# A change to a kernel

A Trainium2 kernel in raw Bass. Each change is traced through the code before it is run; then its result is given, and at the end why.

## The inputs

From the reference program:

~~~python
D_MODEL = 1024
BATCH = 1
SEQ = 256
DEPTH = 2
A_HEADS = 4
A_KEY_DIM = 128
A_VAL_DIM = 128
A_KEY_WIDTH = A_HEADS * A_KEY_DIM
A_WIDTH = A_HEADS * A_VAL_DIM
HGRN_CHUNK = 64
B_WIDTH = D_MODEL - A_WIDTH
B_BLOCKS = 8
B_BLOCK_DIM = B_WIDTH // B_BLOCKS
B_CONV = 4
RG_C = 8.0
C_HEADS = 16
C_HEAD_DIM = D_MODEL // C_HEADS
Q_BLOCK = 128
D_FF = 2816
FFN_CONV = 3
EPS = 1e-6
N_EVEN = (DEPTH + 1) // 2
N_ODD = DEPTH // 2
EVEN_SIZES = (A_KEY_WIDTH, A_KEY_WIDTH, A_WIDTH, A_WIDTH, B_WIDTH, B_WIDTH)
EVEN_IN = sum(EVEN_SIZES)
ODD_SIZES = (D_MODEL, D_MODEL, D_MODEL, C_HEADS)
ODD_IN = sum(ODD_SIZES)
N_MIXERS = 2
N_EVEN_2 = (DEPTH + 1) // 2
N_ODD_2 = DEPTH // 2
MLA_HEADS = 16
QK_NOPE = 64
QK_ROPE = 32
V_DIM = 64
Q_LORA = 384
KV_LORA = 256
MLA_IN = Q_LORA + KV_LORA + QK_ROPE
ROPE_THETA = 10000.0
NEG_INF = -1e30
S5_GROUP = 16
S5_GROUPS = D_MODEL // S5_GROUP
S5_STATE = 64
DT_MIN = 0.001
DT_MAX = 0.1
N_EXPERTS = 8
TOP_K = 2
D_FF_EXPERT = 3584
def setup_inputs(seed=0):
    out = dict(first_inputs(seed))
    for name, value in second_inputs(seed + 1).items():
        if name != "x":
            out[name + "_2"] = value
    return out
def setup_inputs(seed=0):
    import zlib
    import numpy as np
    out = dict(_drawn_inputs(seed))
    spreads = {}
    factors = {'hgrn_lb_logits': 4.924,
     'rg_ba': 8.0,
     'rg_bx': 8.0,
     'ffn_conv_b': 3.364,
     'mix_norm_2': 2.893,
     'mla_q_norm_2': 8.0,
     'mla_kv_norm_2': 5.224,
     's5_lambda_re_2': 64.0,
     's5_lambda_im_2': 26.824,
     's5_log_dt_2': 39.2,
     's5_b_re_2': 59.384,
     's5_b_im_2': 50.248,
     's5_c_re_2': 29.936,
     's5_c_im_2': 51.24,
     'ffn_norm_2': 3.825}
    for name, (base, spread) in spreads.items():
        noise = np.random.default_rng([zlib.crc32(name.encode()), seed]).standard_normal(out[name].shape)
        drawn = base * np.exp(spread * noise) if base else spread * noise
        out[name] = __import__('jax').numpy.asarray(drawn.astype(out[name].dtype))
    for name, factor in factors.items():
        out[name] = (out[name] * factor).astype(out[name].dtype)
    return out
~~~

## The kernel

This version passes the check below. Parts that the changes do not touch are left out, as marked.

~~~python
from contextlib import ExitStack
import numpy as np
import concourse.bass as bass
from concourse import mybir
P = 128
T = 256
D = 1024
KD = D // P
HEADS = 16
HD = D // HEADS
ROPE = 32
EPS = 1e-6
# ... lines 13 to 20 left out
EXPERTS = 8
# ... lines 22 to 30 left out
UP, DOWN = 2 * D, D
RING = 4
PLACES = 2 * RING
# ... lines 34 to 41 stand in the diff
F32 = mybir.dt.float32
ALU = mybir.AluOpType
ACT = mybir.ActivationFunctionType
AX = mybir.AxisListType
TURN_A = 6.28125
TURN_B = float(np.float32(np.floor((2 * np.pi - TURN_A) * 2.0**21) / 2.0**21))
TURN_C = float(np.float32(2 * np.pi - TURN_A - TURN_B))
INV_TURN = float(np.float32(1 / (2 * np.pi)))
# ... lines 50 to 58 left out
def phase_units(name):
# ... lines 60 to 65 left out
    if name == "mla_uv":
        return [2 * D]
# ... lines 68 to 117 left out
CST = {}
_t = 0
for _name, _c in [("ident", P), ("mask", P), ("rot", P), ("chunk", T), ("time", T), ("iota8", 8), ("before", P), ("pair", PAIRS)]:
# ... lines 121 to 123 left out
class Order:
    def __init__(self, eng, sem):
        self.eng, self.sem, self.n = eng, sem, 0
    def mark(self, instruction):
        instruction.then_inc(self.sem, 1)
        self.n += 1
        return self.n
    def wait(self, n=None):
        self.eng.wait_ge(self.sem, self.n if n is None else n)
def build_program(nc, a):
    ctx = ExitStack()
    with ctx:
# ... lines 136 to 145 left out
        proj = sb("proj", [P, 20, T])
        vtok = sb("vtok", [P, 2, D])
# ... lines 148 to 157 left out
        stat = sb("stat", [P, HEADS, 9])
        tiny = sb("tiny", [P, 24, 8])
        idx = sb("idx", [P, 2, 8], mybir.dt.uint32)
# ... lines 161 to 167 stand in the diff
        rot = cst[:, CST["rot"]:CST["rot"] + P]
        chunk_mask = cst[:, CST["chunk"]:CST["chunk"] + T]
        time_row = cst[:, CST["time"]:CST["time"] + T]
        before = cst[:, CST["before"]:CST["before"] + P]
# ... lines 172 to 175 left out
        def part(start, tiles=1):
            return scr[:, start * T:(start + tiles) * T]
        ps = ctx.enter_context(nc.psum_tensor("ps", [P, 8, 512], F32))
# ... lines 179 to 196 left out
        def y_sum(d):
            return ps[:, d // 5, d % 5 * CAP:d % 5 * CAP + CAP]
        def pair(f, k):
            return ps[:, 4 + f % 2 * 2 + k, 0:T]
        def gate_up(f, k):
            return ps[:, 4 + f % 2, k * CAP:(k + 1) * CAP]
# ... lines 203 to 238 left out
        at = {n: sem("at_" + n) for n in (
# ... lines 240 to 248 left out
        combined, first_copied = sem("combined"), sem("first_copied")
        moe_loaded = [sem(f"moe_loaded{i}") for i in range(PLACES)]
        moe_free = sem("moe_free")
# ... lines 252 to 258 stand in the diff
        st = part(24, 6)
        vt = vtok[0:CHUNK].rearrange("p a (b n) -> p (a b) n", n=P)
        kt = yT[0:CHUNK].rearrange("p a (b n) -> p (a b) n", n=P)
        sc = proj[0:CHUNK, 4:8].rearrange("p a n -> p (a n)")
        xc = part(30, 4).rearrange("p (a n) -> p a n", a=4)
        rm = part(34, 4).rearrange("p (a n) -> p a n", a=4)
        ra, gr_, gi_ = proj[:, 8:12], mixT[:, 4:8], sq[:, 4:8]
        gbuf, vbuf, hid = ([part(4 * k + i) for i in range(4)] for k in range(3))
        gnorm, vnorm = ([part(24 + 2 * k + i) for i in range(2)] for k in range(2))
        UNITS = FF_TILES // FT_UNIT
        x_half = [[hT[:, 4 * i:4 * i + 4, g * P:(g + 1) * P] for i in range(2)] for g in range(2)]
        x_sum = [vtok[:, i // 2, i % 2 * 512:i % 2 * 512 + 512].rearrange("p (c n) -> p c n", c=4)
# ... lines 271 to 281 left out
        raw = [part(4 + 2 * k, 2).rearrange("p (f n) -> p f n", f=2) for k in range(2)]
        scaled2 = [part(24 + 2 * k, 2).rearrange("p (f n) -> p f n", f=2) for k in range(2)]
        acted2 = [part(2 * i, 2).rearrange("p (f n) -> p f n", f=2) for i in range(2)]
        hid2 = [part(8 + 2 * i, 2).rearrange("p (f n) -> p f n", f=2) for i in range(2)]
        def mid(k, n):
            return sq[:, 4 * k + n, 0:P]
        vals2 = part(28, 2).rearrange("p (f n) -> p f n", f=2)
# ... lines 289 to 295 left out
        mraw = part(0, 6).rearrange("p (a n) -> p a n", a=6)
        mnorm = part(6, 5).rearrange("p (a n) -> p a n", a=5)
        qpe_raw = part(12, 4).rearrange("p (a n) -> p a n", a=4)
        kpe, cos, sin, ang, turns, red, mag_ = (part(i) for i in (16, 17, 18, 19, 20, 21, 11))
        mask3 = part(22, 2)[:, 0:3 * P]
        posf = scr[0:1, 24 * T:25 * T]
        onesrow = scr[0:1, 25 * T:25 * T + P]
        tmp = part(30, 2).rearrange("p (a n) -> p a n", a=2)
        pbuf, pTs = ([scr[:, (at_ + 3 * i) * P:(at_ + 3 * i + 3) * P] for i in range(4)]
                     for at_ in (2 * 26, 2 * 32))
        halves = [part(i, 2).rearrange("p (a n) -> p a n", a=4)
                  for i in (*range(0, 12, 2), *range(20, 34, 2))]
        sv = halves[0]
        ss, scs, sA, sB, sC, sD = (halves[1 + 2 * i:3 + 2 * i] for i in range(6))
# ... lines 310 to 316 stand in the diff
        ysum = part(26, 3)[:, 0:KD * CAP].rearrange("p (a n) -> p a n", a=KD)
        posm = part(24)[:, 0:2 * 8].rearrange("p (g n) -> p g n", g=2)
        sel = part(25)[:, 0:2 * 8].rearrange("p (g n) -> p g n", g=2)
        mixd = [part(32)[:, 0:P], part(32)[:, P:2 * P]]
        s5p = part(34, 3).rearrange("p (a n) -> p a n", a=24)
        k0T = part(37).rearrange("p (q n) -> p q n", q=KD)
        abar = mixT[:].rearrange("p a n -> p (a n)").rearrange("p (r t c) -> p r t c", r=2, t=S5_TILES)
        aT = proj[:, 8:16].rearrange("p a n -> p (a n)").rearrange("p (r q n) -> p r q n", r=2, q=KD)
        caT = part(12, 8).rearrange("p (r q n) -> p r q n", r=2, q=KD)
        xin = yT[:].rearrange("p a n -> p (a n)").rearrange("p (g d) -> p g d", g=2)
        spare = [part(20, 4), part(28, 4)]
# ... lines 328 to 330 left out
        bT = vtok[:].rearrange("p r (q n) -> p r q n", n=P)
        cT = yT[:].rearrange("p a n -> p (a n)").rearrange("p (r q n) -> p r q n", r=2, q=KD)
        DT, LA, ANG, TRN, RED, MAG, SIN, ABS, COS, AR, AI, DEN, GR, GI, PHI, S1, AFULL, MAG2, PHI2 = range(19)
        (LMAX, LD0, LD1, LD2, LSUM, LREC, LB, OML, SPA, SPE, SPL, SPM, SP4, SP8, LG0, LG1, MX0, MX1,
         IX0, IX1, CB0, CB1, GA, GB) = range(24)
        scale_of = {"fox": 1.0, "mla": float(np.float32((HD + ROPE) ** -0.5))}
        at0 = {"fox": 0, "mla": HEADS}
        mix_at = {"fox": KD, "mla": 2 * KD}
        mix0 = {"even_out": 0, "odd_out": KD, "mla_o": 2 * KD}
        tile_slots = [(len(LOADED) - SLOTS + h // 2) % SLOTS for h in range(PLACES)]
# ... lines 341 to 353 stand in the diff
        def _(sp):
            for g in range(2):
                sp.dma_start(xin[:, g], a["x"][g]).then_inc(x_loaded[g], 16)
# ... lines 357 to 362 left out
            for name in STREAM:
                sizes, u0, w = phase_units(name), UNIT0[name], a["w_" + name]
                def load(u, unit, name=name, sizes=sizes, w=w, u0=u0):
                    sp.wait_ge(slot_free, unit + u0 + 1)
                    sp.dma_start(slots[(u0 + u) % SLOTS][:, 0:sizes[u]],
                                 w[bass.ds(unit, 1), :, 0:sizes[u]].rearrange("o p n -> p (o n)")
                                 ).then_inc(slot_loaded[(u0 + u) % SLOTS], 16)
                fours = len(sizes) // SLOTS if name in FFN and name != "ffn2" else 0
                if fours:
                    with sp.Fori(0, fours) as i:
                        for u in range(SLOTS):
                            load(u, i * SLOTS + u)
                for u in range(fours * SLOTS, len(sizes)):
                    if name == "even_in" and u == 0:
                        continue
                    load(u, u)
# ... lines 379 to 388 left out
            def load_tile(h, unit):
                sp.dma_start(places[h], a["w_moe"][bass.ds(unit, 1), :, :].rearrange(
# ... lines 391 to 394 left out
            for h in range(RING):
                sp.wait_ge(moe_free, RING + h + 1)
                load_tile(h, TILES - RING + h)
            with sp.Fori(2, TILES // RING - 1) as i:
                for h in range(RING):
                    sp.wait_ge(moe_free, i * RING + h + 1)
                    load_tile(RING + h, i * RING + h)
            for g in range(2):
                sp.wait_ge(out_taken, 2 * (g + 1))
                sp.dma_start(a["out"][g], proj[:, 0:8].rearrange("p a n -> p (a n)")[
                    :, g * D:(g + 1) * D]).then_inc(out_stored, 16)
            sp.wait_ge(out_stored, 32)
        @block.gpsimd
        def _(pool):
            pool.memset(ones[:, :], 1.0).then_inc(cleared, 1)
            pool.memset(xbp[:, :, 0:3], 0.0).then_inc(cleared, 1)
# ... lines 411 to 418 stand in the diff
            pool.wait_ge(hg["scopied"], 2)
            pool.affine_select(out=sc, in_=sc, pattern=[[0, 16], [1, CHUNK]], base=0,
                               channel_multiplier=-1, compare_op=ALU.is_ge, fill=0.0
                               ).then_inc(hg["masked"], 1)
            pool.wait_ge(mix_ready, KD)
# ... lines 424 to 445 stand in the diff
            for n in range(4):
                pool.indirect_dma_start(
                    out=returned[n], out_offset=None, in_=rows_out,
                    in_offset=bass.IndirectOffsetOnAxis(ap=back_row[:, n:n + 1], axis=0)
# ... lines 450 to 452 left out
        def _(act):
            own = Order(act, act_own)
            def squares(name, src, ready, first, at_=0):
                for c in range(dict(NORMS)[name]):
                    act.wait_ge(ready, first + c + 1)
                    act.activation(sq[:, at_ + c], src[:, c], ACT.Square).then_inc(sq_ready, 1)
# ... lines 459 to 560 left out
            def attention(kind):
                n0 = at0[kind]
                p0 = n0 // 2
                def exponents(h):
# ... lines 565 to 567 left out
                    act.activation(pbuf[h % 4][:, 0:P], ps[:, 4 + h % 4, 0:P], ACT.Exp,
                                   bias=stat[:, h, 3:4], scale=scale_of[kind],
                                   accum_out=stat[:, h, 5:6])
                    act.activation(pbuf[h % 4][:, P:3 * P], ps[:, 4 + h % 4, P:3 * P], ACT.Exp,
                                   bias=stat[:, h, 4:5], scale=scale_of[kind],
# ... lines 573 to 600 left out
            def take_values(n0, scale=None):
                for i in range(4):
                    act.wait_ge(at["vtile"], n0 + i + 1)
                    half, g = divmod(i, 2)
                    act.activation(vtok[:, g, half * 512:half * 512 + 512], ps[:, 2 * g + half, :],
                                   ACT.Copy, scale=1.0 if scale is None else scale[:, g:g + 1]
                                   ).then_inc(at["vtaken"], 1)
            def fox():
# ... lines 609 to 614 left out
                own.wait()
                own.mark(act.activation(fa, fa, ACT.Exp, scale=-1.0))
                own.wait()
# ... lines 618 to 683 left out
            def s5_parameters(k):
# ... lines 685 to 691 left out
                own.wait()
                act.activation(s5p[:, COS], s5p[:, ABS], ACT.Sin, scale=-1.0,
                               bias=float(np.pi / 2)).then_inc(s5["trig"], 1)
            def mla():
# ... lines 696 to 702 left out
                own.wait()
# ... lines 704 to 720 left out
            def s5_mixer():
# ... lines 722 to 729 left out
                def sincos(q):
# ... lines 731 to 734 left out
                    own.wait()
                    act.activation(scs[q % 2], scs[q % 2], ACT.Sin, scale=-TWO_PI_SAFE,
                                   bias=float(np.pi / 2)).then_inc(s5["sincos"], 1)
# ... lines 738 to 772 left out
            def take_tokens(half):
                act.wait_ge(mo["hturned"], half + 1)
                for g in range(2):
# ... lines 776 to 778 left out
                    if half == 0:
                        own.wait()
                        own.mark(act.activation(col[:, 26 + g:27 + g], col[:, 24 + g:25 + g], ACT.Copy,
                                                bias=EPS, scale=1.0 / D))
                    own.wait()
                if half:
                    for g in range(2):
                        act.activation(col[:, g:g + 1], col[:, 24 + g:25 + g], ACT.Sqrt,
                                       bias=col[:, 26 + g:27 + g], scale=1.0 / D).then_inc(rt["root"], 1)
# ... lines 788 to 797 left out
            def experts():
# ... lines 799 to 811 left out
                with act.Else():
                    experts_gathered()
                    act.activation(stat[:, 0, 0:1], ones[:, 0:1], ACT.Sqrt)
                    act.wait_ge(moe_free, RING + EXPERTS * FE_TILES)
# ... lines 816 to 818 left out
                    act.wait_ge(mo["ystored"], 16 * (EXPERTS - 1))
# ... lines 820 to 831 left out
            def final_norm():
                for g in range(2):
                    for half in range(2):
# ... lines 835 to 839 left out
                        own.wait()
# ... lines 841 to 843 left out
                    own.wait()
                    act.activation(col[:, 4 + g:5 + g], col[:, 25 + 2 * g:26 + 2 * g], ACT.Sqrt,
                                   bias=col[:, 28 + g:29 + g], scale=1.0 / D).then_inc(fin["root"], 1)
            act.wait_ge(cleared, 1)
            own.mark(act.activation(stat[:, 0, 0:1], ones[:, 0:1], ACT.Sqrt))
            for g in range(2):
# ... lines 850 to 852 left out
                own.wait()
                act.activation(col[:, g:g + 1], col[:, 24 + g:25 + g], ACT.Sqrt, bias=EPS,
                               scale=1.0 / D).then_inc(lead_act, 1)
# ... lines 856 to 860 left out
            own.wait()
            own.mark(act.activation(tiny[:, SPE, 0:4], tiny[:, SPA, 0:4], ACT.Exp, scale=-1.0))
            own.wait()
# ... lines 864 to 885 left out
        def _(pe):
# ... lines 887 to 920 left out
            def linear(phase, src, ready, first, some=None, ring=WORK, bank0=4):
                tiles, k = LINEAR[phase]
                per = UNIT_TILES if k == KD else tiles
                for i in some or range(tiles):
# ... lines 925 to 936 left out
                    if i % per == per - 1 or i == tiles - 1:
                        pe.wait_ge(tile_ready, n + 1)
                        pe.sem_inc(slot_free, 1)
# ... lines 940 to 950 left out
            def feed_forward(phase):
# ... lines 952 to 1000 left out
                pe.sem_inc(slot_free, 1)
            def dense_seven(phase):
# ... lines 1003 to 1071 left out
                pe.sem_inc(slot_free, 1)
            def hgrn_rglru():
                tiles = LINEAR["even_in"][0]
                def project(i):
# ... lines 1076 to 1089 left out
                    if i % UNIT_TILES == UNIT_TILES - 1 or i == tiles - 1:
                        pe.wait_ge(tile_ready, i + 1)
                        pe.sem_inc(slot_free, 1)
# ... lines 1093 to 1183 left out
            def attention(kind, products):
# ... lines 1185 to 1207 left out
                def output(p):
                    pe.wait_ge(at["eventaken"], p0 + p + 1)
                    pe.wait_ge(at["oddtaken"], p0 + p + 1)
                    if p >= 2:
                        pe.wait_ge(mix_ready, mix_at[kind] + p - 1)
# ... lines 1213 to 1219 left out
                pe.wait_ge(at["vtaken"], 4 if kind == "fox" else 8)
# ... lines 1221 to 1239 left out
            def values(phase, src, k, n0):
                units = len(phase_units(phase))
                for half in range(2):
# ... lines 1243 to 1251 left out
                    if units == 2 or half == 1:
                        pe.wait_ge(at["vtile"], n0 + 2 * half + 2)
                        pe.sem_inc(slot_free, 1)
# ... lines 1255 to 1315 left out
            def s5_mixer():
# ... lines 1317 to 1350 left out
                def glu(i, chunks):
# ... lines 1352 to 1363 left out
                    if chunks[-1] == KD - 1:
                        m.then_inc(tile_ready, 1)
                        if i % UNIT_TILES == UNIT_TILES - 1 or i == 2 * KD - 1:
                            pe.wait_ge(tile_ready, n + 1)
                            pe.sem_inc(slot_free, 1)
                pe.wait_ge(s5["bbar"], 2)
                for n in range(16):
                    r, q = divmod(n, 8)
                    m = pe.transpose(ps[:, 4 + n // 4, (n % 4) * P:(n % 4 + 1) * P],
                                     bbar[:, r, 4 * q:4 * q + 4, :].rearrange("p t c -> p (t c)"),
                                     ident)
# ... lines 1375 to 1386 left out
                for n in range(16):
# ... lines 1388 to 1390 left out
                    m = pe.transpose(ps[:, 4 + n // 4, (n % 4) * P:(n % 4 + 1) * P],
                                     abar[:, r, 4 * q:4 * q + 4, :].rearrange("p t c -> p (t c)"),
                                     ident)
# ... lines 1394 to 1418 left out
            def turn_tokens(c):
# ... lines 1420 to 1422 left out
                for g in range(2):
                    m = pe.transpose(turned_chunk(g, c), xT[:, c, g * P:(g + 1) * P], ident)
# ... lines 1425 to 1431 left out
            def router():
# ... lines 1433 to 1443 left out
                for c in range(KD):
                    m = pe.matmul(ps[:, 6 + c // 4, c % 4 * P:c % 4 * P + P],
                                  v("final_norm", c).to_broadcast([P, P]), ident, start=True, stop=True,
# ... lines 1447 to 1449 left out
            def experts_dense():
                pe.sem_inc(mo["gathered"], 2 * EXPERTS)
                pe.wait_ge(rt["comb"], 2)
                pe.wait_ge(fin["rowtaken"], 2)
                for e in range(EXPERTS):
                    for g in range(2):
                        m = pe.matmul(acc(e)[:, g * P:(g + 1) * P],
                                      tiny[:, CB0 + g, e:e + 1].to_broadcast([P, P]), ident,
# ... lines 1458 to 1462 left out
                for c in range(KD):
                    for g in range(2):
                        m = pe.matmul(ps[:, 4 + c // 2, c % 2 * T + g * P:c % 2 * T + (g + 1) * P],
                                      vtok[:, g, c * P:(c + 1) * P], mixd[g], start=True, stop=True,
# ... lines 1467 to 1470 left out
                for b in range(4):
                    pe.matmul(ps[:, b, 0:1], ident, mask[:, 0:1], start=True, stop=False,
                              skip_group_check=True)
                def expert(e, first=False, last=False):
                    def place(f):
                        if first and f < RING or last and f >= FE_TILES - RING:
                            return f % RING
                        return RING + f % RING
                    def up(f):
                        if first and f < RING:
                            pe.wait_ge(moe_loaded[f], 16)
                        elif last and f >= FE_TILES - RING:
                            pe.wait_ge(moe_loaded[f % RING], 32)
                        else:
                            pe.wait_ge(moe_loaded[RING + f % RING], e * (16 * GROUPS) + 16 * (f // RING))
# ... lines 1486 to 1508 left out
                pe.wait_ge(moe_free, RING + EXPERTS * FE_TILES)
                pe.sem_inc(acc_ready, KD)
                pe.wait_ge(x_ready, X_VERSION["mf"] * KD)
                for c in range(KD):
                    for g in range(2):
                        m = pe.transpose(out_chunk(g, c), xT[:, c, g * P:(g + 1) * P], ident)
# ... lines 1515 to 1541 stand in the diff
                    for d in range(KD):
                        m = pe.transpose(ps[0:CAP, bank0 + d // 4, d % 4 * P:d % 4 * P + P],
                                         ysum[:, d], ident)
                        if d % 4 == 3:
                            m.then_inc(mo["yturned"], 1)
                def turn_place():
                    pe.wait_ge(mo["weighted"], 2)
                    for g in range(2):
                        m = pe.transpose(ps[0:CAP, 2, g * P:(g + 1) * P], weighted[:, g], ident)
# ... lines 1551 to 1555 left out
                def up(j, place, loads, inputs=None):
                    pe.wait_ge(moe_loaded[place], loads)
                    for k in range(2):
                        for c in range(KD):
                            if inputs is not None and k == 0 and c % 4 == 0:
                                pe.wait_ge(mo["xready"], inputs + c // 4)
                            for s in range(0, P, STRIP):
                                o = (k * KD + c) * P + s
                                m = pe.matmul(gate_up(j, k)[s:s + STRIP],
                                              ups[place][:, o:o + STRIP], xg[:, c], start=c == 0,
                                              stop=c == KD - 1, skip_group_check=True)
                        m.then_inc(up_ready, 1)
                def down(j, place, hids):
                    pe.wait_ge(hid_ready, hids)
                    for d in range(KD):
                        for s in range(0, P, STRIP):
                            o = d * P + s
                            m = pe.matmul(y_sum(d)[s:s + STRIP], downs[place][:, o:o + STRIP],
                                          hid[j][:, 0:CAP], start=False, stop=False,
                                          skip_group_check=True)
                    m.then_inc(moe_free, 1)
                def four(e, i, first=False, before_last=False, last=False):
# ... lines 1578 to 1580 left out
                    for j in range(RING):
                        here = j if lead else RING + j
                        if j + 1 < RING:
# ... lines 1584 to 1586 left out
                        elif not last:
                            up(0, RING, at(16, 16), at(2, 3))
                        down(j, here, at(RING, FT0["moe"] + j + 1))
                def open_sums(copies):
                    if copies is not None:
                        pe.wait_ge(mo["yetaken"], copies)
# ... lines 1593 to 1613 stand in the diff
                    four(EXPERTS - 2, i)
                turn_place()
                open_sums(2 * (EXPERTS - 2) + 2)
# ... lines 1617 to 1628 left out
            def experts():
                pe.sem_inc(moe_free, RING)
                pe.wait_ge(mo["flag"], 1)
                pe.wait_ge(mo["posm"], 2)
# ... lines 1633 to 1637 left out
            pe.sem_inc(slot_free, SLOTS)
# ... lines 1639 to 1644 left out
            for c in range(KD):
                if c == KD // 2:
                    pe.wait_ge(lead_dve, 3)
                for g in range(2):
                    m = pe.transpose(acc(c)[:, g * P:(g + 1) * P], vtok[:, g, c * P:(c + 1) * P], ident)
# ... lines 1650 to 1674 left out
        def _(dve):
            own = Order(dve, dve_own)
            def step(instruction):
                own.mark(instruction)
                own.wait()
# ... lines 1680 to 1717 left out
            def hgrn_rglru():
# ... lines 1719 to 1747 left out
                own.wait()
# ... lines 1749 to 1792 left out
                for h in range(A_HEADS):
# ... lines 1794 to 1798 left out
                    if h == 0:
                        dve.wait_ge(mo["scattered"], ZEROED)
# ... lines 1801 to 1841 left out
            def fox():
# ... lines 1843 to 1857 left out
                dve.tensor_copy(col[:, 0:2], ps[:, 0, 0:2]).then_inc(at["rcoltaken"], 1)
# ... lines 1859 to 1872 left out
            def feed_forward(phase, conv):
# ... lines 1874 to 1881 left out
                def convolve(j, f, half, buf, done, count):
# ... lines 1883 to 1886 left out
                    dve.wait_ge(conv_step, count)
# ... lines 1888 to 1955 left out
            def dense_seven(phase, conv):
                layer = {"ffn0": 0, "ffn1": 1}.get(phase, 0)
                def take_up(u, k):
# ... lines 1959 to 1963 left out
                    own.wait(own.n - 1)
                    own.mark(dve.tensor_tensor(u4, u2, product(k, P5), ALU.add))
                    own.mark(dve.tensor_tensor(u3, u2, product(k, P7), ALU.add))
                    own.wait(own.n - 1)
                    own.mark(dve.tensor_tensor(raw[k][:, 1, 0:P], u4, product(k, P3), ALU.add))
                    own.wait(own.n - 1)
                    own.mark(dve.tensor_tensor(raw[k][:, 0, P:T], u3, product(k, P4), ALU.subtract))
                    own.mark(dve.tensor_tensor(raw[k][:, 1, P:T], u3, product(k, P5), ALU.add))
                    own.wait()
                    dve.tensor_tensor(scaled2[k], raw[k], rstd[:, None, :].to_broadcast([P, 2, T]),
                                      ALU.mult).then_inc(up_scaled, 1)
                def convolve(u, half, src, dst):
                    count, first = 3 * HID0[phase] + 6 * u, half * 2 + 1
# ... lines 1977 to 1983 left out
                    for j in range(2):
                        dve.wait_ge(conv_step, count + first + j)
# ... lines 1986 to 2120 left out
            def s5_mixer():
# ... lines 2122 to 2136 left out
                own.wait()
                phase(0)
                for q in range(KD):
# ... lines 2140 to 2153 left out
                    own.wait()
# ... lines 2155 to 2159 left out
                    own.wait()
# ... lines 2161 to 2168 left out
                    own.wait()
# ... lines 2170 to 2172 left out
                    own.wait()
# ... lines 2174 to 2192 left out
            def router():
                dve.wait_ge(rt["logits"], 1)
                ix = tiny[:, IX0:IX0 + 2, :]
                lg = [col[:, 8 + 8 * g:16 + 8 * g] for g in range(2)]
                dve.tensor_copy(col[:, 8:24], ps[:, 2, 0:16]).then_inc(rt["sums"], 1)
# ... lines 2198 to 2200 left out
                own.wait()
                for g in range(2):
                    own.mark(dve.max_index(idx[:, g, :], tiny[:, MX0 + g, :], lg[g]))
                own.wait()
                step(dve.tensor_copy(ix, idx[:, :, :]))
                for g in range(2):
                    own.mark(dve.tensor_scalar(tiny[:, LD0 + g, :], iota8, tiny[:, IX0 + g, 1:2], None,
                                               ALU.is_equal))
                own.wait()
                for g in range(2):
                    dve.scalar_tensor_tensor(out=sel[:, g], in0=iota8, scalar=tiny[:, IX0 + g, 0:1],
# ... lines 2212 to 2214 left out
                step(dve.reciprocal(col[:, 2:4], col[:, 0:2]))
                for g in range(2):
                    dve.tensor_scalar(tiny[:, GA, g:g + 1], tiny[:, MX0 + g, 1:2],
                                      tiny[:, MX0 + g, 0:1], col[:, 2 + g:3 + g], ALU.subtract,
# ... lines 2219 to 2222 left out
                own.mark(dve.scalar_tensor_tensor(
                    out=posm[:].rearrange("p g n -> p (g n)"), in0=ps[:, 3, 0:16], scalar=1.0,
                    in1=sel[:].rearrange("p g n -> p (g n)"), op0=ALU.add, op1=ALU.mult))
                own.wait()
                dve.tensor_scalar(crowded[:, :], tiny[:, LMAX, 0:1], float(CAP), None, ALU.is_gt
# ... lines 2228 to 2235 stand in the diff
                step(dve.tensor_tensor(tiny[:, GA, 0:2], tiny[:, GA, 0:2], tiny[:, GB, 0:2],
                                       ALU.mult))
                for g in range(2):
                    own.mark(dve.tensor_scalar(tiny[:, LG0 + g, :], iota8, tiny[:, IX0 + g, 0:1],
                                               tiny[:, GB, g:g + 1], ALU.is_equal, ALU.mult))
                    own.mark(dve.tensor_scalar(tiny[:, LD0 + g, :], iota8, tiny[:, IX0 + g, 1:2],
                                               tiny[:, GA, g:g + 1], ALU.is_equal, ALU.mult))
                own.wait()
                for g in range(2):
                    dve.tensor_tensor(tiny[:, CB0 + g, :], tiny[:, LG0 + g, :], tiny[:, LD0 + g, :],
                                      ALU.add).then_inc(rt["comb"], 1)
                dve.wait_ge(rt["comb"], 2)
                slot_rows()
            def slot_rows():
                for g in range(2):
                    for k in range(2):
                        own.mark(dve.scalar_tensor_tensor(
                            out=where[:, 2 * g + k, :], in0=iota8, scalar=tiny[:, IX0 + g, k:k + 1],
# ... lines 2254 to 2271 stand in the diff
                    dve.wait_ge(fin["root"], g + 1)
                    step(dve.reciprocal(col[:, 6 + g:7 + g], col[:, 4 + g:5 + g]))
                    for half in range(2):
                        dve.scalar_tensor_tensor(
                            out=tokens(2 * g + half), in0=tokens(2 * g + half),
                            scalar=col[:, 6 + g:7 + g], in1=gain_row[:, half * 512:(half + 1) * 512],
                            op0=ALU.mult, op1=ALU.mult).then_inc(out_taken, 1)
            def experts_gathered():
                count = cst[:, CST["time"] + T // 2:CST["time"] + T // 2 + CAP]
                def take_input(e):
                    for b in range(2):
                        dve.wait_ge(mo["gathered"], 2 * e + b + 1)
                        dve.tensor_tensor(
                            xg[:, 4 * b:4 * b + 4],
                            ps[:, (2 if e else 0) + b, 0:4 * CAP].rearrange("p (c n) -> p c n", c=4),
                            v("ffn_norm", 8 + 4 * b, 4).rearrange("p (c o) -> p c o", o=1
                                                                  ).to_broadcast([P, 4, CAP]),
                            ALU.mult).then_inc(mo["xready"], 1)
                def weights(e):
                    for g in range(2):
                        dve.tensor_scalar(weighted[:, g], count, posm[:, g, e:e + 1],
                                          tiny[:, CB0 + g, e:e + 1], ALU.is_equal, ALU.mult
                                          ).then_inc(mo["weighted"], 1)
                def hidden(e, f):
                    n = e * FE_TILES + FT0["moe"] + f
                    dve.wait_ge(gate_act, n + 1)
                    dve.tensor_tensor(hid[f % 4][:, 0:CAP], gbuf[f % 4][:, 0:CAP],
                                      gate_up(f, 1), ALU.mult).then_inc(hid_ready, 1)
                def take_sums(e):
                    dve.wait_ge(moe_free, RING + (e + 1) * FE_TILES)
                    for d, n in ((0, 5), (5, 3))[0:1 if e == EXPERTS - 1 else 2]:
                        dve.tensor_copy(ysum[:, d:d + n], ps[:, d // 5, 0:n * CAP].rearrange(
                            "p (a n) -> p a n", a=n)).then_inc(mo["yetaken"], 1)
                def take_turned(e):
                    if e:
                        dve.wait_ge(mo["ystored"], 16 * e)
                    for b in range(1 if e == EXPERTS - 1 else 2):
                        dve.wait_ge(mo["yturned"], 2 * e + b + 1)
                        dve.tensor_copy(ye[:, b * 512:(b + 1) * 512],
                                        ps[0:CAP, (2 if e == EXPERTS - 1 else 6) + b, :]
# ... lines 2312 to 2315 left out
                def add_returned(n):
                    g, k = divmod(n, 2)
                    step(dve.scalar_tensor_tensor(
                        out=tok[:, g], in0=returned[n], scalar=tiny[:, (GB, GA)[k], g:g + 1],
                        in1=tok[:, g] if k else vtok[:, g], op0=ALU.mult, op1=ALU.add))
                take_input(0)
                dve.wait_ge(mo["htaken"], 4)
                for e in range(EXPERTS):
                    for f in range(FE_TILES):
                        if f % RING == 0 and f < FE_TILES - RING:
                            if f == 0:
                                dve.wait_ge(mo["xready"], 2 * GROUPS * e + 2)
                            dve.sem_inc(mo["xready"], 2)
                        if f == FE_TILES - 1 and e < EXPERTS - 1:
# ... lines 2330 to 2339 stand in the diff
                            weights(e + 1)
                        if e == EXPERTS - 1 and f == 1:
                            dve.wait_ge(mo["pturned"], 1)
                            dve.tensor_copy(place, ps[0:CAP, 2, 0:T]).then_inc(mo["place"], 1)
# ... lines 2344 to 2347 left out
                    take_sums(e)
                take_turned(EXPERTS - 1)
                for n in range(4):
# ... lines 2351 to 2357 stand in the diff
                        dve.tensor_scalar(mixd[g], ident, col[:, 2 + g:3 + g], None, ALU.mult
                                          ).then_inc(rt["diag"], 1)
                    dve.wait_ge(rt["taken"], 4)
# ... lines 2361 to 2368 left out
            for g in range(2):
                dve.wait_ge(lead_act, g + 1)
                step(dve.reciprocal(col[:, 2 + g:3 + g], col[:, g:g + 1]))
                for some in ((slice(0, D),), (slice(0, D // 2), slice(D // 2, D)))[g]:
                    dve.tensor_scalar(vtok[:, g, some], xin[:, g, some], col[:, 2 + g:3 + g], None,
# ... lines 2374 to 2381 left out
            own.wait()
# ... lines 2383 to 2440 left out
def ffn_units(gate, up, down):
# ... lines 2442 to 2445 left out
    out[:, :, 2] = down.reshape(n, FT_UNIT, P, D).transpose(0, 2, 1, 3).reshape(n, P, -1)
# ... lines 2447 to 2449 left out
def layouts(i):
    f = {}
    f["x"] = i["x"].reshape(2, P, D)
    q, forget, values, gates, xb, yb = np.split(i["even_w_in"][0], 6, axis=1)
# ... lines 2454 to 2457 left out
    f["w_odd_qk"] = linear_units(odd[:, :2 * D], phase_units("odd_qk"))
    f["w_odd_v"] = odd[:, 2 * D:3 * D].reshape(KD, P, 2, 512).transpose(2, 1, 0, 3).reshape(2, P, -1)
    f["wf"] = odd[:, 3 * D:].reshape(KD, P, HEADS).transpose(1, 0, 2)
# ... lines 2461 to 2474 left out
    f["w_mla_uk"] = linear_units(w[:, :, :HD].reshape(KV_LORA, D), phase_units("mla_uk"))
    f["w_mla_uv"] = w[:, :, HD:].reshape(2, P, D).transpose(1, 0, 2).reshape(1, P, -1)
    f["w_mla_o"] = linear_units(i["mla_w_o_2"][0], phase_units("mla_o"))
    f["w_s5_in"] = linear_units(i["s5_w_in_2"][0], phase_units("s5_in"))
    w = i["s5_w_glu_2"][0].reshape(D, 2, KD, P).transpose(0, 2, 1, 3).reshape(D, 2 * D)
# ... lines 2480 to 2531 left out
def kernel(**inputs):
# ... lines 2533 to 2538 left out
    tensors = {n: nc.dram_tensor("in_" + n, x.shape, _mybir.dt.from_np(x.dtype),
                                 kind="ExternalInput").ap() for n, x in arrays.items()}
# ... lines 2541 to 2544 left out
~~~

## The check

Each version is built for the chip and then run in the instruction-level simulator with its race detector on. The run must end, and the outputs must be finite and agree with the reference within bounds. A version can fail by a data race, a semaphore race, a deadlock, NaN or inf, wrong values, a read of memory that it has not written, or a refusal by the build. The simulator fills memory that was never written with NaN and refuses most reads of bytes that still belong to an earlier tile. The race detector takes semaphore waits and drains, with what follows from them, as order. Queue order serves between TensorE's matmuls and transposes, except in the row-tile case below; on another engine it does not order a compute instruction's write after an earlier compute instruction's read, whatever the distance. It also counts as data races, when nothing orders them, two engines on one PSUM bank and 32-partition quadrant, reads included; two matmuls from different row tiles of one tiling mode into one bank and quadrant; and two Pool instructions in which different Q7 cores both read or both write the same 16 partitions, the cores being counted from each operand's start partition. A wait on an engine's compute instruction covers its earlier compute instructions. Most reads of SBUF or PSUM bytes last written under another tensor's name are refused, padding included.

## Change 1, to the kernel above

~~~diff
--- before.py
+++ after.py
@@ -34,8 +34,9 @@
 GROUPS = FE_TILES // RING
 TILES = EXPERTS * FE_TILES
 WEIGHTED_AT = 16
+PICKS_AT = 8
 RETURN_AT = 16
-ZEROED = 16 * (EXPERTS + 3)
+ZEROED = 16 * 3
 CAP = 88
 FT_UNIT = 2
 STRIP = 64
@@ -161,7 +162,6 @@
         col = sb("col", [P, 32])
         crowded = sb("crowded", [P, 1], mybir.dt.int32)
         pos_i = sb("pos_i", [1, T], mybir.dt.int32)
-        rows_in = nc.dram_tensor("rows_in", (EXPERTS * T, D), F32, kind="Internal").ap()
         rows_out = nc.dram_tensor("rows_out", ((EXPERTS + 2) * CAP, D), F32, kind="Internal").ap()
         ident = cst[:, CST["ident"]:CST["ident"] + P]
         mask = cst[:, CST["mask"]:CST["mask"] + P]
@@ -252,7 +252,7 @@
         mo = {n: sem("mo_" + n) for n in (
             "sel", "pos", "posm", "flag", "hturned", "htaken", "pick", "gathered", "xready", "place",
             "yetaken", "yturned", "yeready", "spread", "weighted", "pturned", "rows",
-            "scattered", "loaded", "ystored", "returned")}
+            "scattered", "ystored", "returned")}
         out_turned, out_stored = sem("out_turned"), sem("out_stored")
         kh, lf, bc, eb, en, ed = (part(4 * i, 4) for i in range(6))
         qd, kd, ku, oo, rr = lf, en, ed, kh, bc
@@ -310,7 +310,7 @@
         tok = proj[:, 0:8].rearrange("p a n -> p (a n)").rearrange("p (g d) -> p g d", g=2)
         gain_row = yT[:, 0:4].rearrange("p a n -> p (a n)")
         xg = part(12, 3)[:, 0:KD * CAP].rearrange("p (a n) -> p a n", a=KD)
-        first_picks = [part(i)[:, 0:2 * CAP].rearrange("p (g n) -> p g n", g=2) for i in (22, 23)]
+        picks_of = [part(i)[:, 0:2 * CAP].rearrange("p (g n) -> p g n", g=2) for i in (22, 23)]
         ye = part(18, 4)[0:CAP]
         weighted = part(17)[:, 0:2 * CAP].rearrange("p (g n) -> p g n", g=2)
         place = part(23)[0:CAP]
@@ -341,13 +341,11 @@
         places = [slots[s][:, h % 2 * (UP + DOWN):(h % 2 + 1) * (UP + DOWN)]
                   for h, s in enumerate(tile_slots)]
         ups, downs = [x[:, 0:UP] for x in places], [x[:, UP:UP + DOWN] for x in places]
-        hrow = proj[:, 8:16].rearrange("p a n -> p (a n)").rearrange("p (g d) -> p g d", g=2)
-        xl = proj[0:CAP, 16:20].rearrange("p a n -> p (a n)")
         returned = [yT[:, 4:8].rearrange("p a n -> p (a n)"),
                     xbp[:].rearrange("p a n -> p (a n)")[:, 0:D],
                     rgw[:].rearrange("p k j n -> p (k j n)"), part(34, 4)]
         where = part(25)[:, 16:64].rearrange("p (n c) -> p n c", c=8)
-        slot_row, back_row = idx[:, 0, 0:4], idx[:, 0, 4:8]
+        back_row = idx[:, 0, 4:8]
         no_rows = mixT[0:CAP, 0:4].rearrange("p a n -> p (a n)")
         block = ctx.enter_context(nc.Block())
         @block.sync
@@ -411,8 +409,6 @@
             pool.memset(no_rows, 0.0).then_inc(cleared, 1)
             pool.wait_ge(late_loaded, 16 * 4)
             pool.wait_ge(cleared, 3)
-            for e in range(EXPERTS):
-                pool.dma_start(rows_in[e * T:e * T + CAP, :], no_rows).then_inc(mo["scattered"], 16)
             for e in range(EXPERTS - 1, EXPERTS + 2):
                 pool.dma_start(rows_out[e * CAP:(e + 1) * CAP, :], no_rows
                                ).then_inc(mo["scattered"], 16)
@@ -424,22 +420,9 @@
             for b in (0, 2):
                 pool.tensor_copy(mask3[:, b * P:(b + 1) * P], mask).then_inc(at["maskmade"], 1)
             pool.memset(mask3[:, P:2 * P], 0.0).then_inc(at["maskmade"], 1)
-            def load(e):
-                if e > 2:
-                    pool.wait_ge(mo["loaded"], 16 * (e - 2))
-                pool.dma_start(xl, rows_in[e * T:e * T + CAP, :]).then_inc(mo["loaded"], 16)
             pool.wait_ge(mo["scattered"], ZEROED)
-            pool.wait_ge(mo["rows"], 3)
-            for n in range(4):
-                pool.indirect_dma_start(
-                    out=rows_in, out_offset=bass.IndirectOffsetOnAxis(ap=slot_row[:, n:n + 1], axis=0),
-                    in_=hrow[:, n // 2], in_offset=None).then_inc(mo["scattered"], 16)
-            pool.wait_ge(mo["scattered"], ZEROED + 16 * 4)
-            load(2)
+            pool.wait_ge(mo["rows"], 1)
             for e in range(EXPERTS - 1):
-                if e + 3 < EXPERTS:
-                    pool.wait_ge(mo["gathered"], 2 * (e + 3))
-                    load(e + 3)
                 pool.wait_ge(mo["yeready"], 2 * e + 2)
                 pool.dma_start(rows_out[e * CAP:(e + 1) * CAP, :], ye).then_inc(mo["ystored"], 16)
             pool.wait_ge(mo["ystored"], 16 * (EXPERTS - 1))
@@ -1515,27 +1498,17 @@
                     if c % 4 == 3:
                         m.then_inc(out_turned, 1)
             def experts_gathered():
-                def gather(e):
-                    pe.wait_ge(mo["pick"], 2 * e + 2)
+                def gather(picks, picked, bank0=2):
+                    pe.wait_ge(mo["pick"], picks)
                     for b in range(2):
                         for k in range(4):
                             c = 4 * b + k
                             for g in range(2):
                                 for s in range(0, P, STRIP):
-                                    m = pe.matmul(ps[s:s + STRIP, 2 * e + b, k * CAP:(k + 1) * CAP],
+                                    m = pe.matmul(ps[s:s + STRIP, bank0 + b, k * CAP:(k + 1) * CAP],
                                                   vtok[:, g, c * P + s:c * P + s + STRIP],
-                                                  first_picks[e][:, g], start=g == 0, stop=g == 1,
+                                                  picked[:, g], start=g == 0, stop=g == 1,
                                                   skip_group_check=True)
-                        m.then_inc(mo["gathered"], 1)
-                def turn_rows(loads):
-                    pe.wait_ge(mo["loaded"], loads)
-                    for b in range(2):
-                        for k in range(4):
-                            for s in range(0, P, STRIP):
-                                o = (4 * b + k) * P + s
-                                m = pe.matmul(ps[s:s + STRIP, 2 + b, k * CAP:(k + 1) * CAP],
-                                              xl[:, o:o + STRIP], ident[0:CAP, 0:CAP],
-                                              start=True, stop=True, skip_group_check=True)
                         m.then_inc(mo["gathered"], 1)
                 def turn_sums(copies, bank0=6):
                     pe.wait_ge(mo["yetaken"], copies)
@@ -1593,21 +1566,20 @@
                     for b in range(2):
                         pe.matmul(ps[:, b, 0:1], ident, mask[:, 0:1], start=True, stop=False,
                                   skip_group_check=True)
-                gather(0)
+                gather(2, picks_of[0], 0)
                 up(0, 0, 16, 1)
                 open_sums(None)
                 four(0, 0, first=True)
-                gather(1)
                 with pe.Fori(1, GROUPS) as i:
                     four(0, i)
-                turn_rows(16)
+                gather(4, picks_of[1])
                 open_sums(2)
                 pe.wait_ge(fin["rowtaken"], 2)
                 turn_sums(2)
                 with pe.Fori(1, EXPERTS - 2) as e:
                     with pe.Fori(0, GROUPS) as i:
                         four(e, i)
-                    turn_rows(e * 16 + 16)
+                    gather(e * 2 + 4, picks_of[1])
                     open_sums(e * 2 + 2)
                     turn_sums(e * 2 + 2)
                 with pe.Fori(0, GROUPS) as i:
@@ -2228,8 +2200,8 @@
                                   ).then_inc(mo["flag"], 1)
                 dve.tensor_scalar(posm[:], posm[:], -1.0, None, ALU.add).then_inc(mo["posm"], 2)
                 dve.wait_ge(mo["posm"], 2)
-                picks(0)
-                picks(1)
+                picks(0, picks_of[0])
+                picks(1, picks_of[1])
                 dve.wait_ge(rt["exp"], 1)
                 step(dve.tensor_scalar(tiny[:, GB, 0:2], tiny[:, GA, 0:2], 1.0, None, ALU.add))
                 step(dve.reciprocal(tiny[:, GB, 0:2], tiny[:, GB, 0:2]))
@@ -2254,18 +2226,18 @@
                             in1=posm[:, g], op0=ALU.is_equal, op1=ALU.mult))
                 own.wait()
                 step(dve.tensor_reduce(where[:, 4, 0:4], where[:, 0:4, :], AX.X, ALU.add))
-                for at_, rows in ((0, T), (4, CAP)):
+                for at_, rows in ((4, CAP),):
                     own.mark(dve.scalar_tensor_tensor(
                         out=where[:, 5, at_:at_ + 4].rearrange("p (g k) -> p g k", g=2),
                         in0=tiny[:, IX0:IX0 + 2, 0:2], scalar=float(rows),
                         in1=where[:, 4, 0:4].rearrange("p (g k) -> p g k", g=2),
                         op0=ALU.mult, op1=ALU.add))
                 own.wait()
-                dve.tensor_copy(idx[:, 0, :], where[:, 5, :]).then_inc(mo["rows"], 1)
-            def picks(e):
+                dve.tensor_copy(back_row, where[:, 5, 4:8]).then_inc(mo["rows"], 1)
+            def picks(e, buf):
                 count = cst[:, CST["time"] + T // 2:CST["time"] + T // 2 + CAP]
                 for g in range(2):
-                    dve.tensor_scalar(first_picks[e][:, g], count, posm[:, g, e:e + 1], col[:, 2 + g:3 + g],
+                    dve.tensor_scalar(buf[:, g], count, posm[:, g, e:e + 1], col[:, 2 + g:3 + g],
                                       ALU.is_equal, ALU.mult).then_inc(mo["pick"], 1)
             def final_norm():
                 for g in range(2):
@@ -2330,10 +2302,8 @@
                             dve.wait_ge(up_ready, 2 * (e * FE_TILES + FT0["moe"] + f) + 2)
                             take_input(e + 1)
                         hidden(e, f)
-                        if e == 0 and f in (RING, RING + 1):
-                            g = f - RING
-                            dve.tensor_scalar(hrow[:, g], vtok[:, g], col[:, 2 + g:3 + g], None,
-                                              ALU.mult).then_inc(mo["rows"], 1)
+                        if 0 < e < EXPERTS - 1 and f == PICKS_AT:
+                            picks(e + 1, picks_of[1])
                         if e and f == 0:
                             take_turned(e - 1)
                         if e == EXPERTS - 2 and f == WEIGHTED_AT:
@@ -2351,7 +2321,6 @@
                     add(n, 4 + n).then_inc(fin["tokens"], 1)
             def experts():
                 with dve.If(dve.value_load(crowded[0:1, 0:1], min_val=0, max_val=1) == 1):
-                    dve.sem_inc(mo["rows"], 2)
                     dve.sem_inc(mo["yeready"], 2 * EXPERTS)
                     dve.sem_inc(dve_own, 4)
                     for g in range(2):
~~~

### Trace

1. Hunks in order.
 - Constants: `PICKS_AT = 8` is added and `ZEROED` goes from 16 * 11 to 16 * 3.
 - DRAM `rows_in` is removed, semaphore `mo["loaded"]` is removed, and `first_picks` is renamed `picks_of` (scratch parts 22 and 23).
 - `hrow`, `xl` and `slot_row` are removed; `back_row` stays as `idx[:, 0, 4:8]`.
 - Pool: eight zeroing DMAs, the scatter, and every `load(e)` go; the wait on `mo["rows"]` becomes 1.
 - PE: `gather` takes a pick count, a buffer and a bank; `turn_rows` goes; the calls around the expert loops change.
 - DVE: `picks(e, buf)`; `slot_rows` writes only columns 4 to 8; `picks(e + 1, picks_of[1])` at f = 8 replaces the `hrow` writes; `sem_inc(mo["rows"], 2)` goes from the dense branch.

2. Zeroing. Is `ZEROED` = 48 reachable? The remaining loop `for e in range(EXPERTS - 1, EXPERTS + 2)` issues three DMAs at +16, which is 48. Both waits, on Pool and at `h == 0` on DVE, ask for that full total, so an intermediate value of several transfers cannot satisfy them. The wait in `hgrn_rglru` still covers the reads of `no_rows`.

3. Row indices. `slot_rows` writes `where[:, 5, 4:8]`, waits on its own, then copies those four columns to `back_row`, +1 on `mo["rows"]`. Pool waits for 1. The uint32 columns 0:4 lose their reader together with the scatter. The dense branch gave +2 only to meet the old 3; `slot_rows()` runs inside `router`, ahead of the branch, so the single increment still arrives there. The counts agree.

4. Operands of the new gather. `vtok` and `picks_of[k]` are SBUF, and the output is `ps[s:s + 64, bank0 + b, k * 88:(k + 1) * 88]`, at most 352 columns of a 512-column bank. Both g steps contract all 128 partitions, with `start=g == 0`. Expert 0 uses banks 0 and 1 and the others banks 2 and 3, matching `(2 if e else 0) + b` in `take_input`. Nothing illegal appears.

5. Overwriting `picks_of[1]`. DVE writes the picks for e + 1 at f = 8 of expert e. PE must have finished gathering expert e by then. If that gather is ahead of expert e's matmuls, `hidden` waits on `gate_act`, which follows those matmuls in PE order, so the earlier read is covered. Parts 22 and 23 do not meet `ye` (18 to 21) or `weighted` (17). `place` also lies in part 23 and is written only at expert 7, f = 1. This spot depends on the position of the gathers, which is counted next.

6. Gathers counted on PE.
 - Before the change: `gather(0)`, `gather(1)` after the first four tiles, `turn_rows(16)` after expert 0, then `turn_rows(e * 16 + 16)` for e = 1 to 5. The first Pool load was `load(2)`, so `turn_rows(16)` fetched expert 2, and after expert e the rows of e + 2 were turned. That makes eight gathers, experts 0 to 7, and `gathered` reaches 16.
 - After: `gather(2, picks_of[0], 0)` for expert 0, `gather(4, picks_of[1])` after expert 0's loop, then `gather(e * 2 + 4, picks_of[1])` for e = 1 to 5, needing 6, 8, 10, 12, 14. That is seven gathers, and `gathered` reaches 14. The picks total 2 + 2 + 6 * 2 = 16, so one pair of picks is never consumed by a printed call. Lines 1617 to 1628 are left out but unchanged, and the old eight are all printed.

7. Does expert 1 get its input in time? GROUPS = 3584 / 128 / 4 = 7, FE_TILES = 28. In `four`, the last j issues `up(0, RING, at(16, 16), at(2, 3))`: the first up product of the following group, ahead of `down(3, ...)`. In `up`, `pe.wait_ge(mo["xready"], inputs + c // 4)`. Reading `at(n, base)` as n per group plus base (its definition is left out), this needs 3 and 4 after group 0, 5 and 6 after group 1, and 15 and 16 after group 6 of expert 0.

8. Supply of `xready`. `take_input(0)` gives 2. DVE adds 2 at f = 0, 4, 8, 12, 16, 20 (`f < FE_TILES - RING`, that is, f < 24), six times: 2 + 12 = 14. The fifteenth comes only from `take_input(1)`, called at f = 27 with e = 0. The values match: `dve.wait_ge(mo["xready"], 2 * GROUPS * e + 2)` at e = 1 asks for 16, confirming that each expert owns 14 and that the next one's input is 15 and 16.

9. `take_input(1)` begins with `dve.wait_ge(mo["gathered"], 2 * e + b + 1)`, which is 3. At that point PE has issued only `gather(2, picks_of[0], 0)`, so `gathered` is 2. The increments to 3 and 4 belong to `gather(4, picks_of[1])`, which sits after `with pe.Fori(1, GROUPS) as i: four(0, i)`. PE is inside the last trip, i = 6, j = 3, waiting for `xready` >= 15. So PE waits for DVE and DVE waits for a PE instruction queued behind PE's own wait. In the old code `gather(1)` after `four(0, 0)` had put `gathered` at 4 long before.

10. Could another increment release it? `pe.sem_inc(mo["gathered"], 2 * EXPERTS)` is only in `experts_dense`, the other branch. `dve.sem_inc(mo["xready"], 2)` is exhausted at f = 20. ACT and Pool raise neither in the printed lines. Pool is itself waiting for `yeready`. No exit is visible.

11. Does the run take the gathered branch? The flag is an expert count above 88; 256 tokens with two choices over 8 experts average 64. The dense branch would hide the fault, but the average leaves room below the limit, and the gathered path is the subject of the change.

12. Weighing. Earlier instructions touched by the change close in steps 2 to 4. The circular wait at the end of expert 0 holds on every schedule once the gathered branch is taken, and the missing eighth gather of step 6 would stop expert 7 even if it were passed. The forecast is a hang before any output is stored.

Verdict before the run: it deadlocks (chance of passing: 4 in 100).

### Result

The version deadlocked.

~~~text
DeadlockException: Deadlock detected!
simulate(): machine quiescent with 43 timeline(s) still parked — deadlock:
  core 0 I-14552: parked on SemWait { wait: SyncWait { sync_type: semaphore, id: 240, ant_name: Some("mo_gathered"), wait_mode: sem_ge_imm, wait_value: Some(3), wait_reg: None }, receive_overhead_ns: 7 }
  core 0 I-15162: parked on SemWait { wait: SyncWait { sync_type: semaphore, id: 232, ant_name: Some("moe_free"), wait_mode: sem_ge_reg, wait_value: None, wait_reg: Some("SP_tmp_295") }, receive_overhead_ns: 0 }
  core 0 I-1676: parked on SemWait { wait: SyncWait { sync_type: semaphore, id: 126, ant_name: Some("up_ready"), wait_mode: sem_ge_reg, wait_value: None, wait_reg: Some("Activation_tmp_1673") }, receive_overhead_ns: 8 }
  core 0 I-329: parked on SemWait { wait: SyncWait { sync_type: semaphore, id: 245, ant_name: Some("mo_yeready"), wait_mode: sem_ge_imm, wait_value: Some(2), wait_reg: None }, receive_overhead_ns: 8 }
  core 0 I-7396: parked on SemWait { wait: SyncWait { sync_type: semaphore, id: 241, ant_name: Some("mo_xready"), wait_mode: sem_ge_reg, wait_value: None, wait_reg: Some("PE_tmp_7393") }, receive_overhead_ns: 29 }
[cut]
~~~

## Trying a fix

Step 9 found the circular wait: I-14552 parked on mo_gathered 3, I-7396 on mo_xready. Step 6's missing gather belongs to it. Each expert's input must be gathered before the preceding expert's last group; restoring the old lead, with picks two experts ahead, supplies eight gathers.

~~~diff
--- before.py
+++ after.py
@@ -1571,7 +1571,8 @@
                 open_sums(None)
                 four(0, 0, first=True)
+                gather(4, picks_of[1])
                 with pe.Fori(1, GROUPS) as i:
                     four(0, i)
-                gather(4, picks_of[1])
+                gather(6, picks_of[1])
                 open_sums(2)
                 pe.wait_ge(fin["rowtaken"], 2)
@@ -1580,5 +1581,5 @@
                     with pe.Fori(0, GROUPS) as i:
                         four(e, i)
-                    gather(e * 2 + 4, picks_of[1])
+                    gather(e * 2 + 6, picks_of[1])
                     open_sums(e * 2 + 2)
                     turn_sums(e * 2 + 2)
@@ -2303,6 +2304,6 @@
                             take_input(e + 1)
                         hidden(e, f)
-                        if 0 < e < EXPERTS - 1 and f == PICKS_AT:
-                            picks(e + 1, picks_of[1])
+                        if e < EXPERTS - 2 and f == PICKS_AT:
+                            picks(e + 2, picks_of[1])
                         if e and f == 0:
                             take_turned(e - 1)
~~~

Expert 1 is gathered after the first four tiles; experts 2 to 7 after experts 0 to 5. Picks and `gathered` both reach 16. `picks_of[1]` is rewritten at f = 8, behind `gate_act` of a tile that PE issues after the previous gather, and banks 2 and 3 are refilled after `xready` shows them taken. The remaining risk is a later use of `vtok`, `col` or part 23 in left-out lines; it looks small. Chance of passing: 87 in 100.

The patched version passed the check.

In the patched version the input gathers stay off DRAM, with eight in all. It was not run on a chip, and the hunks were not tested alone. The patch cures the fault; of change 1 it alters only the places, the number and the pick counts of the gathers and the lead of the picks. Step 6's missing gather does not belong to the circular wait of step 9: it is a second fault, which the patch mends as well. "Before the preceding expert's last group" is too strict: the need is before `up(0, RING, ...)` in that group. In the printed lines, `pe.sem_inc(mo["gathered"], 2 * EXPERTS)` is left without a waiter in the dense branch.

## Why change 1 failed

The rule comes from the code and the message: a wait cannot be met by an increment queued behind a wait that depends on it. Before the change, `gather(1)` stood after the first four tiles and `turn_rows` ran two experts ahead, so each gather was queued ahead of the PE wait that needs it. A chip would hang too; the Trainium skill's page on debugging hangs lists unsatisfiable semaphore waits as a cause (not run).

The trace in hindsight. Steps 7 to 9 decided it, and the result bears them out.

Step 7 rested on the left-out `at`, as it said; the parked register wait prints no value. Step 11's average of 64 did not settle the branch; the message does, since `experts_dense` raises `mo["gathered"]` by 16 and a wait for 3 would not stay parked there.

Step 6's second fault is real by count: seven gathers reach 14, while `take_input(7)` needs 15 and 16 (not run alone). The patched version needs picks of 2, 4 and 6, then `e * 2 + 6` for e = 1 to 5, ending at 16. Step 5's condition holds there: the gather that reads `picks_of[1]` precedes the tile whose `gate_act` DVE awaits before it writes the next picks, so no further wait is needed.

To carry over. When a change removes or moves a producer that ran ahead of its consumer, count the remaining producer calls and how far ahead each stands, and check that no wait needs, directly or through another engine, an increment queued behind that same wait.
